# A change to a kernel

A Trainium2 kernel in raw Bass. Each change is traced through the code before it is run; then its result is given, and at the end why.

## The inputs

From the reference program:

~~~python
D_MODEL = 1024
BATCH = 1
SEQ = 256
DEPTH = 1
CHUNK = 64
CONV_A_GROUPS = 8
CONV_A_GROUP_DIM = D_MODEL // 16
CONV_A_DIM = CONV_A_GROUPS * CONV_A_GROUP_DIM
CONV_A_WIDTH = 3
DN_HEADS = 4
DN_HEAD_DIM = D_MODEL // 8
DN_DIM = DN_HEADS * DN_HEAD_DIM
DN_CONV_WIDTH = 4
MIX_DIM = CONV_A_DIM + DN_DIM
IN_PROJ_DIM = 3 * CONV_A_DIM + 4 * DN_DIM + 2 * DN_HEADS
N_GROUPS = 4
EXPERTS_PER_GROUP = 8
N_EXPERTS = N_GROUPS * EXPERTS_PER_GROUP
TOP_K = 2
EXPERT_FF = D_MODEL // 2
MOE_BLOCK = 128
EPS = 1e-6
DEPTH_2 = 2
N_EVEN = (DEPTH_2 + 1) // 2
N_ODD = DEPTH_2 // 2
RET_HEADS = 4
RET_DV = D_MODEL // 2 // RET_HEADS
RET_DK = RET_DV
ROPE_BASE = 10000.0
GLA_HEADS = 4
GLA_DV = D_MODEL // 2 // GLA_HEADS
GLA_DK = GLA_DV // 2
GLA_RANK = 16
GLA_TAU = 16.0
AB_IN = sum(AB_SIZES)
HGRN_DK = 128
HGRN_HEADS = D_MODEL // HGRN_DK
HGRN_DV = D_MODEL // HGRN_HEADS
C_IN = 4 * D_MODEL
D_FF = ((8 * D_MODEL // 3 + 255) // 256) * 256
N_EXPERTS_2 = 8
_drawn_inputs = setup_inputs
def setup_inputs(seed=0):
    out = dict(first_inputs(seed))
    for name, value in second_inputs(seed + 1).items():
        if name != "x":
            out[name + "_2"] = value
    return out
def setup_inputs(seed=0):
    import zlib
    import numpy as np
    out = dict(_drawn_inputs(seed))
    spreads = {}
    factors = {'norm_mix_g_2': 2.91,
     'norm_ffn_g_2': 9.13,
     'final_norm_g_2': 8.076,
     'gla_b_a2_2': 4.074,
     'ret_norm_g_2': 22.853,
     'gla_norm_g_2': 8.0,
     'hgrn_lb_logits_2': 8.0,
     'hgrn_norm_g_2': 30.417}
    for name, (base, spread) in spreads.items():
        noise = np.random.default_rng([zlib.crc32(name.encode()), seed]).standard_normal(out[name].shape)
        drawn = base * np.exp(spread * noise) if base else spread * noise
        out[name] = __import__('jax').numpy.asarray(drawn.astype(out[name].dtype))
    for name, factor in factors.items():
        out[name] = (out[name] * factor).astype(out[name].dtype)
    return out
~~~

## The kernel

This version passes the check below. Parts that the changes do not touch are left out, as marked.

~~~python
from contextlib import ExitStack
import concourse.bass as bass
from concourse import mybir
import numpy as np
F32 = mybir.dt.float32
F32R = mybir.dt.float32r
I32 = mybir.dt.int32
ALU = mybir.AluOpType
ACT = mybir.ActivationFunctionType
AX_X = mybir.AxisListType.X
EXP_LN = "natural_log_exp_and_others"
P = 128
T = 256
NT = T // P
D = 1024
KC = D // P
# ... lines 17 to 23 left out
SLOTS2, CHUNK = 16, 2048
# ... lines 25 to 27 left out
LOADS2 = ([("g", 0, k) for k in range(8)] + [("u", 0, k) for k in range(8)] + [("g", 1, k) for k in range(8)]
# ... lines 29 to 31 left out
LEVELS = (32, 16, 8, 4, 2, 1)
# ... lines 33 to 52 left out
_SMALL = [("mix_g", 8), ("ffn_g", 8), ("final_g", 8), ("mix2_g", 16), ("ffn2_g", 16), ("final2_g", 8),
# ... lines 54 to 94 left out
class Steps:
    def __init__(self, sem, label, known, found):
        self.sem, self.label, self.known, self.found, self.n = sem, label, known, found, 0
    def step(self):
        self.n += 1
        return self.sem, 1
# ... lines 101 to 103 left out
    def at(self, what):
        return self.sem, self.known[self.label, what] if self.known else 1
    def last(self, back=0):
        return self.sem, self.n - back
def program(nc, known, A):
    found = {}
    ctx = ExitStack()
    with ctx:
        def sb(name, shape, dt=F32):
            return ctx.enter_context(nc.sbuf_tensor(name, shape, dt))
        def sem(name):
            return ctx.enter_context(nc.semaphore(name))
        def steps(label):
            return Steps(sem(label), label, known, found)
        def two_views(name, shape, cuts):
            with ExitStack() as parts:
                rounded = [parts.enter_context(nc.sbuf_tensor(f"{name}_r{n}", [P, size], F32R))
                           for n, size in enumerate(cuts)]
# ... lines 122 to 138 left out
        before = consts[:, C_BEFORE:C_BEFORE + P]
        def level_mask(n):
            return consts[:, C_LEVEL + n * P:C_LEVEL + (n + 1) * P]
        def param(name, n=1, at=0):
            return small[:, SMALL[name] + at:SMALL[name] + at + n]
# ... lines 144 to 153 left out
        def bank(b, n=1):
            return psum[:, b:b + n, :].rearrange("p b c -> p (b c)")
# ... lines 156 to 165 left out
        loaded_small = sem("loaded_small")
        loaded_consts = sem("loaded_consts")
        loaded_x = [sem(f"loaded_x_{r}") for r in range(4)]
        landed = {part: [sem(f"{part}_landed_{s}") for s in range(SLOTS)]
                  for part in ("one", "two")}
        gate_landed = [[sem(f"moe1_gate_landed_{x}_{half}") for half in range(2)] for x in range(2)]
        up_landed = [[[sem(f"moe1_up_landed_{p}_{x}_{half}") for half in range(2)] for x in range(2)] for p in range(2)]
        down_landed = [sem(f"moe1_down_landed_{where}") for where in ("even", "odd", "second")]
        loaded_positions = sem("loaded_positions")
        out_written = sem("out_written")
        stages = ("mix1", "route1", "mix2", "ffn", "hgrn", "route2", "final")
# ... lines 177 to 181 left out
        for m in ("moe1", "moe2"):
            moe_sems[m] = {w: sem(f"{m}_{w}") for w in (
                "gate_done", "up_done", "silu_done", "hidden_done", "hiddenT_done", "hiddenT_kept",
                "down_done", "y_kept", "shareT_done", "shareT_kept", "spread_done", "spread_added",
                "gathered", "gathered_kept", "pick_ready", "share_ready", "start")}
        moe2_used, y_lo_kept, share_summed = sem("moe2_used"), sem("moe2_y_lo_kept"), sem("moe2_share_summed")
        landed2 = [sem(f"moe2_landed_{s}") for s in range(SLOTS2)]
        def cols(w, c0, n=512):
            return w[:, c0:c0 + n].rearrange("(k p) n -> p k n", p=P), KC, n
        def rows(w, r0, k):
            return w[r0:r0 + k * P, :].rearrange("(k p) n -> p k n", p=P), k, D
        w_in, w_out = A["w_in"][0], A["w_out"][0]
        ab_in, ab_out = A["ab_w_in_2"][0], A["ab_w_out_2"][0]
        c_in, c_out = A["c_w_in_2"][0], A["c_w_out_2"][0]
# ... lines 196 to 214 left out
        def piece(part, name):
            n = order[part].index(name)
# ... lines 217 to 220 left out
        def slot_of(part, name):
            return order[part].index(name) % DENSE_SLOTS
# ... lines 223 to 229 left out
        PAIRS = NE1 // 2
# ... lines 231 to 234 left out
        hi_at = 2400 + NT * D + 3584 + 768 + 560 + 1024
        def chunk(at):
            n = at % SLOTS2
            if n < 2 * SLOTS:
                return ring[:, SLOT_ORDER[n // 2], n % 2 * CHUNK:(n % 2 + 1) * CHUNK]
            return carve(hi_at + (n - 2 * SLOTS) * CHUNK, CHUNK)
        def two_chunks(at):
# ... lines 242 to 250 stand in the diff
        a_pos = carve(tail_at + HC * 8, T).bitcast(I32)
        gate_at = [ring[:, x, :] for x in range(2)]
        up_at = [[ring[:, SLOTS - 1, :], carve(11424, PIECE)], [ring[:, 2, :], ring[:, 3, :]]]
# ... lines 254 to 256 left out
        def _(sp):
# ... lines 258 to 260 left out
            def send(view, slot, landed_sem):
                src, k, n = view
                sp.dma_start(ring[:, slot, 0:k * n].rearrange("p (k n) -> p k n", n=n), src)\
                    .then_inc(landed_sem, 16)
            def send_part(part, pieces, wait_before=None, after_first=None):
                for n, (name, view) in enumerate(pieces):
# ... lines 267 to 275 left out
                    if name.startswith("ffn_gu"):
                        for half, (src, k, w) in enumerate(view):
                            sp.dma_start(ring[:, slot, :].rearrange("p (k a n) -> p k a n", a=2, n=256)[:, :, half, :],
                                         src).then_inc(landed[part][slot], 16)
# ... lines 280 to 282 left out
            def send_half(w, to, landed_sem, half):
                w = w.rearrange("e (p k) n -> p (e k) n", p=P)
                at = slice(half * HALF, (half + 1) * HALF)
                sp.dma_start(to[:, at].rearrange("p (k n) -> p k n", n=FF1), w[:, 4 * half:4 * half + 4, :])\
# ... lines 287 to 291 left out
            def send_down(e, where):
                sp.dma_start(down_at[where].rearrange("p (k n) -> p k n", n=D),
# ... lines 294 to 317 left out
            with sp.Fori(1, trips1) as j:
                sp.reg_alu(this_reg, j, PAIRS // 2 - 1, op=ALU.add)
                sp.reg_alu(this_reg, this_reg, PAIRS // 2 - 1, op=ALU.bitwise_and)
                sp.reg_alu(next_reg, j, PAIRS // 2 - 1, op=ALU.bitwise_and)
                this, following = (sp.snap(r, min_val=0, max_val=PAIRS // 2 - 1) for r in (this_reg, next_reg))
                for p in range(2):
                    second = [sp.snap((this * 4 + (2 + x)) if p == 0 else (following * 4 + x), min_val=0, max_val=NE1 - 1)
                              for x in range(2)]
                    third = [sp.snap(following * 4 + (2 * p + x), min_val=0, max_val=NE1 - 1) for x in range(2)]
# ... lines 327 to 345 left out
            def positions():
                sp.wait_ge(moe_sems["moe1"]["spread_added"], trips1 * 8 + 1)
                sp.dma_start(a_pos, A["positions"]).then_inc(loaded_positions, 16)
            send_part("two", TWO, after_moe1, positions)
            def moe2_load(e, at):
                what, b, n = LOADS2[at]
                c0, Q = BLOCKS2[b]
                e = slice(e, e + 1) if isinstance(e, int) else bass.ds(e, 1)
                if what == "d":
                    size = Q // P * D
                    r0 = c0 + n * Q
                    src = wd2[e, r0:r0 + Q, :].rearrange("e (p c) n -> p (e c n)", p=P)
                    to = two_chunks(at)
                else:
# ... lines 360 to 366 stand in the diff
                    moe2_load(0, at)
            sp.wait_ge(*V["hgrn"].at("x_out3"))
            for at in range(2 * SLOTS, SLOTS2):
                moe2_load(0, at)
            def moe2_loads(i, e, first=0):
                for at in range(first, len(LOADS2)):
                    if LOADS2[at] is JOINED:
                        continue
                    behind = at + 1 if LOADS2[at][0] == "d" else at
                    sp.wait_ge(moe2_used, i * len(LOADS2) + (behind + 1 - SLOTS2))
                    moe2_load(e, at)
            moe2_loads(0, 0, SLOTS2)
# ... lines 379 to 387 left out
            for half, name in enumerate(("h1", "h")):
                sp.wait_ge(*V["final"].at(name))
# ... lines 390 to 392 left out
        SQ = carve(0, KC * T)
# ... lines 394 to 400 left out
        def norm_scalar(act, st, waits):
# ... lines 402 to 404 left out
            nc.scalar.activation(RSTD, bank(7)[:, 0:T], ACT.Ln, bias=eps_col, scale=1.0 / D).then_inc(*s.step())
# ... lines 406 to 411 left out
        def norm_tensor(pe, st, r, sq=SQ):
            pe.wait_ge(*S[st].at(f"n_sq{r}"))
            for k in (2 * r, 2 * r + 1):
                mm = nc.tensor.matmul(bank(7)[:, 0:T], ones[:, :], sq[:, k * T:(k + 1) * T],
                                      start=(k == 0), stop=(k == KC - 1))
            if r == 3:
                mm.then_inc(*E[st].step())
                E[st].name("n_sum")
        def with_gain(dve, st, gain, r, ready):
            dve.wait_ge(*ready)
            nc.vector.tensor_tensor(quarter(hT, r), quarter(xT, r),
                                    gain[:, 2 * r:2 * r + 2].unsqueeze(2).to_broadcast([P, 2, T]), ALU.mult)\
                .then_inc(*V[st].step())
            V[st].name(f"gain{r}")
        def normed(dve, st, after=lambda r: None):
# ... lines 427 to 447 left out
        def round_next(act, st, part, names, name, half):
            after = names[names.index(name) + 1]
            if not after.startswith("out"):
                weights_hi_of(act, st, part, after, (2 * half, 2 * half + 1), before=name)
# ... lines 452 to 483 left out
        def weights_hi_of(act, st, part, name, quarters, before=None):
# ... lines 485 to 576 left out
        class OutProjection:
            def __init__(self, pe, st, part, tag, src, early, waits):
                self.pe, self.st, self.part, self.tag, self.early, self.done = pe, st, part, tag, early, 0
                self.src = src.rearrange("p (k t) -> p k t", t=T)
                self.waits = waits
            def block(self, b, chunks, first):
                wt, _, _ = piece(self.part, f"{self.tag}_{b // 4}")
                w = wt.rearrange("p (k n) -> p k n", n=512)
                for k in chunks:
                    mm = nc.tensor.matmul(bank(b // 2)[:, (b % 2) * T:(b % 2 + 1) * T],
                                          w[:, k, (b % 4) * P:(b % 4 + 1) * P], self.src[:, k, :],
# ... lines 588 to 602 left out
            def finish(self, ready, following, warm=0):
# ... lines 604 to 607 left out
                for b in range(8):
                    mm = self.block(b, late, False)
                    if b % 2:
                        mm.then_inc(*E[self.st].step())
                        E[self.st].name(f"{self.tag}_{b // 4}_{b % 4 // 2}")
                        if b > 1:
                            following(b // 2 - 1)
# ... lines 615 to 618 left out
        def free_by(st, names, name, marks):
            n = names.index(name)
# ... lines 621 to 647 left out
        def mixer1_tensor(pe):
# ... lines 649 to 652 left out
            for r in range(4):
                norm_tensor(pe, st, r)
# ... lines 655 to 658 left out
            tail = param("tail1", 64).rearrange("p (k n) -> p k n", n=8)
# ... lines 660 to 818 left out
        def mixer1_scalar(act):
# ... lines 820 to 825 left out
            nc.scalar.activation(RSTD, bank(7)[:, 0:T], ACT.Ln, bias=eps_col, scale=1.0 / D).then_inc(*s.step())
# ... lines 827 to 832 left out
            def gates():
# ... lines 834 to 838 left out
                nc.scalar.activation(m1_g[:, 96:100], param("a_log", 4), ACT.Exp).then_inc(*s.step())
                s.name("gates")
            def keep(name, out, func=ACT.Copy, parts=range(2)):
                b0 = 2 * (PROJ1.index(name) % 2)
                for half in parts:
# ... lines 844 to 856 left out
            keep("a_c", lambda half: two(m1_ac, half), parts=(0,))
# ... lines 858 to 938 left out
        def mixer1_vector(dve):
# ... lines 940 to 966 left out
            nc.vector.tensor_scalar(gcol["t0"], gcol["t0"], 1e37, 1.0, ALU.min, ALU.add).then_inc(*v.step())
# ... lines 968 to 975 left out
            for n, w in enumerate("qkv"):
                for half in range(2):
                    dve.wait_ge(*s.at(f"{w}_{half}"))
                for tap in range(4):
                    for b in range(4):
# ... lines 981 to 986 left out
                        else:
                            dve.wait_ge(*v.last(3))
                            nc.vector.scalar_tensor_tensor(out, m1_convin[:, blk, tap:tap + T], wt, out,
                                                           ALU.mult, ALU.add).then_inc(*v.step())
# ... lines 991 to 1022 left out
            for tap in range(3):
                for b in range(4):
# ... lines 1025 to 1027 left out
                    else:
                        dve.wait_ge(*v.last(3))
                        nc.vector.scalar_tensor_tensor(y[:, b, :], m1_ahx[:, b, tap:tap + T], w, y[:, b, :],
                                                       ALU.mult, ALU.add).then_inc(*v.step())
# ... lines 1032 to 1096 left out
            for c in range(NCH):
# ... lines 1098 to 1104 left out
                if c < NCH - 1:
# ... lines 1106 to 1108 left out
                    for h in range(H4):
# ... lines 1110 to 1112 left out
                        else:
                            nc.vector.scalar_tensor_tensor(m1_S[c % 2][:, hs], m1_S[(c - 1) % 2][:, hs],
                                                           m1_g[:, 100 + 4 * h + c:101 + 4 * h + c], bank(5)[:, hs],
                                                           ALU.mult, ALU.add).then_inc(*v.step())
# ... lines 1117 to 1120 left out
            nc.vector.scalar_tensor_tensor(yb, bank(6, 2), param("dn_g"), m1_X, ALU.mult, ALU.mult).then_inc(*v.step())
# ... lines 1122 to 1125 left out
        def add_residual(dve, st, tag, following, gain):
            for r in range(4):
                dve.wait_ge(*E[st].at(f"{tag}_{r // 2}_{r % 2}"))
                x = quarter(xT, r)
                nc.vector.tensor_tensor(x, x, bank(r).rearrange("p (b t) -> p b t", t=T), ALU.add)\
                    .then_inc(*V[st].step())
                V[st].name(f"x_{tag}_{r}")
                with_gain(dve, following, gain, r, V[st].last())
# ... lines 1134 to 1136 left out
        r_hrow = carve(2400, NT * D)
        r_base = 2400 + NT * D
# ... lines 1139 to 1147 left out
        class Moe:
            def __init__(self, name, st, part, per, slots, experts, units, groups, gain, router, cell, tables):
# ... lines 1150 to 1156 left out
                self.sem = moe_sems[name]
# ... lines 1158 to 1165 left out
            def banks(self, u):
                return (0, 1) if u % 2 == 0 else (4, 5)
        M1 = Moe("moe1", "route1", "moe1", 2, C1, NE1, 1, 4, param("ffn_g", 8), param("router1", 288), 0,
                 r_base + 1024)
        M2 = Moe("moe2", "route2", "moe2", 1, C2, NE2, 1, 0, param("ffn2_g", 8, 8), param("router2", 64), 1,
                 r_base - 560)
        def pick_first(dve, m, slots):
            dve.sem_inc(m.sem["pick_ready"], 1 if m.groups else 5)
# ... lines 1174 to 1179 left out
            ins.then_inc(m.sem["pick_ready"], 1)
# ... lines 1181 to 1224 left out
        def route_scalar(act, m, waits):
# ... lines 1226 to 1231 left out
            nc.scalar.activation(rstd, bank(0)[:, 128:144], ACT.Ln, bias=eps_col, scale=1.0 / D).then_inc(*s.step())
# ... lines 1233 to 1236 left out
            for half in range(2):
                for t in range(NT):
                    act.wait_ge(*e.at(f"hrow{t}{half}"))
                    row = r_hrow[:, t * D:(t + 1) * D]
# ... lines 1241 to 1257 left out
        def route_vector(dve, m):
# ... lines 1259 to 1284 left out
            if g:
# ... lines 1286 to 1296 left out
                do(nc.vector.tensor_scalar(oneg, oneg, BIG, -BIG, ALU.mult, ALU.add))
                for t in range(NT):
                    lt = e4[:, t, g:g + n].rearrange("p (g c) -> p g c", g=g)
                    sel = oneg[:, t, :].unsqueeze(2).to_broadcast([P, g, n // g])
                    do(nc.vector.tensor_tensor(lt, lt, sel, ALU.add))
# ... lines 1302 to 1307 left out
            do(nc.vector.scalar_tensor_tensor(ex, one1, -4 * BIG, ex, ALU.mult, ALU.add))
            first_of_max(ex, top2, cand, best, one2, n)
            do(nc.vector.tensor_tensor(both, one1, one2, ALU.add))
# ... lines 1311 to 1318 left out
            for t in range(NT):
                do(nc.vector.scalar_tensor_tensor(w[:, 600 + t * n:600 + (t + 1) * n],
                                                  bank(1)[:, 64 * t:64 * t + n], 1.0, both[:, t, :],
                                                  ALU.add, ALU.mult))
            do(nc.vector.tensor_scalar(g2, g2, -1.0, None, ALU.add))
# ... lines 1324 to 1326 left out
            def gate_values():
                dve.wait_ge(*s.at("eexp"))
                do(nc.vector.tensor_scalar(w[:, 530:532], w[:, 520:522], 1.0, None, ALU.add))
# ... lines 1330 to 1336 left out
                do(nc.vector.tensor_tensor(gt, gt, one2, ALU.add))
            if not g:
                gate_values()
            if g:
                for t in range(NT):
                    do(nc.vector.scalar_tensor_tensor(m.by_pass(m.slot)[:, t], numbers.unsqueeze(2).to_broadcast([P, m.passes, n]),
                                                      -float(m.slots), g2[:, t, :].unsqueeze(1).to_broadcast([P, m.passes, n]),
                                                      ALU.mult, ALU.add))
# ... lines 1345 to 1348 left out
            else:
# ... lines 1350 to 1356 left out
                do(nc.vector.scalar_tensor_tensor(key, tokens_of, 8.0, consts[:, C_KEY:C_KEY + n],
                                                  ALU.mult, ALU.add))
# ... lines 1359 to 1380 left out
            if g:
                nc.vector.tensor_scalar(m.cell, w[0:1, 540:541], float(m.iters), float(m.iters - 1), ALU.mult, ALU.add)\
                    .then_inc(*v.step())
            else:
                nc.vector.tensor_scalar(m.cell, w[0:1, 540:541], 1.0, float(m.iters), ALU.add, ALU.mult)\
# ... lines 1386 to 1397 left out
        def moe_tensor(pe, m):
            sem_, per, C = m.sem, m.per, m.slots
            s, v = S[m.st], V[m.st]
            def gather(i):
                pe.wait_ge(sem_["pick_ready"], i + 2)
                pe.wait_ge(sem_["gathered_kept"], i + 1)
                for k in range(KC):
                    for t in range(NT):
                        mm = nc.tensor.matmul(bank(7)[:, k * PC:(k + 1) * PC],
                                              r_hrow[:, t * D + k * P:t * D + (k + 1) * P],
# ... lines 1408 to 1425 left out
            def share_transposed(i, shares=1):
                pe.wait_ge(sem_["share_ready"], i + 1 + shares)
                pe.wait_ge(sem_["spread_added"], i * 4 + 1)
# ... lines 1429 to 1431 left out
            def spread_back(i, y=q_y, sharesT=q_shareT, outputs=1):
                pe.wait_ge(sem_["y_kept"], i + outputs)
                pe.wait_ge(sem_["shareT_kept"], i + 2)
                for r in range(4):
                    if r >= 2:
                        pe.wait_ge(sem_["spread_added"], i * 4 + r)
                    for j in range(2):
                        k = 2 * r + j
                        mm = nc.tensor.matmul(bank(5 - r % 2)[:, j * T:(j + 1) * T], y[:, k * P:(k + 1) * P],
                                              sharesT, start=True, stop=True)
                    mm.then_inc(sem_["spread_done"], 1)
            def down(j, p):
# ... lines 1444 to 1449 left out
                w = [at.rearrange("p (f n) -> p f n", n=D) for at in (down_at[p], down_at[2])]
# ... lines 1451 to 1470 left out
            def pair(j, p):
                if not isinstance(j, int) or p:
                    share_transposed(j * 2 + p)
                    spread_back(j * 2 + p)
# ... lines 1475 to 1487 left out
            spread_back(last * 2 + 1, x_y, x_shareT, 3)
        def moe_scalar(act, m):
            sem_ = m.sem
# ... lines 1491 to 1545 left out
        def moe_vector(dve, m):
            sem_, per, C = m.sem, m.per, m.slots
# ... lines 1548 to 1570 left out
            def add_spread(i, after=lambda r: None):
                for r in range(4):
                    dve.wait_ge(sem_["spread_done"], i * 4 + r + 2)
                    x = xT[:, 2 * r:2 * r + 2, :]
                    nc.vector.tensor_tensor(x, x, bank(5 - r % 2).rearrange("p (b t) -> p b t", t=T), ALU.add)\
                        .then_inc(sem_["spread_added"], 1)
                    after(r)
            for w, first in (("share_ready", 2), ("hidden_done", 1), ("spread_added", 5)):
# ... lines 1579 to 1583 left out
            def pair(i):
# ... lines 1585 to 1589 left out
                if not isinstance(i, int) or i:
                    add_spread(i)
# ... lines 1592 to 1604 left out
            nc.vector.tensor_tensor(n_gain[:, 0:KC], param("final_g", 8), param("mix2_g", 8), ALU.mult)\
# ... lines 1606 to 1608 left out
            nc.vector.tensor_tensor(weights[:, :, 4:8], param("final_g", 8).unsqueeze(2).to_broadcast([P, KC, 4]),
                                    param("final_g", 8).unsqueeze(2).to_broadcast([P, KC, 4]), ALU.mult)\
                .then_inc(*V["mix2"].step())
            nc.vector.memset(n_weights[:, 64:96], 0.0).then_inc(*V["mix2"].step())
            for at in range(32, P, 32):
                nc.vector.tensor_copy(param("gla_w", 256)[at:at + 16, :], param("gla_w", 256)[0:16, :])\
                    .then_inc(*V["mix2"].step())
            V["mix2"].name("n_weights")
            dve.wait_ge(*V["mix2"].last())
            dve.wait_ge(sem_["down_done"], n + 2)
            nc.vector.tensor_copy(x_y[PC:2 * PC, 512:1024], bank(2)[PC:2 * PC, :]).then_inc(sem_["y_kept"], 1)
# ... lines 1620 to 1625 stand in the diff
        z_picks = carve_r(0, NT * WIDE)
        z_pick_one = carve_r(8032, 256)
        z_hrow = (hT_r[0][:, :], carve_r(2400, NT * D))
        z_y = (carve_r(1024, D), carve_r(o_y, D))
# ... lines 1630 to 1679 left out
        def moe2_tensor(pe):
            m = M2
            sem_ = m.sem
            e, s, v = E[m.st], S[m.st], V[m.st]
            def gather_first():
                pe.wait_ge(sem_["pick_ready"], 6)
                for r in range(2):
                    for k in range(4 * r, 4 * r + 4):
                        for t in range(NT):
                            mm = nc.tensor.matmul(bank(gather_bank(0) + r)[:, (k % 4) * C2:(k % 4 + 1) * C2],
                                                  r_hrow[:, t * D + k * P:t * D + (k + 1) * P],
                                                  x_pick[:, t * C2:(t + 1) * C2], start=(t == 0), stop=(t == NT - 1))
                    mm.then_inc(sem_["gathered"], 1)
            def gather_one(i):
                pe.wait_ge(sem_["pick_ready"], i + 2)
                for r in range(2):
                    for k in range(4 * r, 4 * r + 4):
                        for t in range(NT):
                            for n in range(2):
                                mm = nc.tensor.matmul(bank(gather_bank(i) + r)[:, (k % 4) * C2:(k % 4) * C2 + MAIN],
                                                      z_hrow[n][:, t * D + k * P:t * D + (k + 1) * P],
# ... lines 1701 to 1703 left out
            def gather_group(i, parts):
# ... lines 1705 to 1707 left out
                for r in parts:
                    if r == 3:
                        pe.wait_ge(sem_["gathered_kept"], gathered_at(first, 0))
                    for k in (2 * r, 2 * r + 1):
                        for t in range(NT):
                            for n in range(2):
                                mm = nc.tensor.matmul(bank(3 + r % 3)[:, k % 2 * WIDE:(k % 2 + 1) * WIDE],
                                                      z_hrow[n][:, t * D + k * P:t * D + (k + 1) * P],
# ... lines 1716 to 1718 left out
            def gate_or_up(i, what, b, ks):
                Q = BLOCKS2[b][1]
                b0 = 0 if what == "g" else 3
                for k in ks:
                    at = LOADS2.index((what, b, k))
                    pe.wait_ge(*moe2_landed(i, at))
# ... lines 1725 to 1736 left out
                                                  w[:, q * Q:(q + 1) * Q], start=(k == 0), stop=(k == KC - 1))
                    mm.then_inc(moe2_used, 1)
            def share_transposed(i):
                pe.wait_ge(sem_["share_ready"], i + 2)
# ... lines 1741 to 1762 stand in the diff
                pe.wait_ge(sem_["hidden_done"], i * 2 + b + 2)
                for j in range(3 if is_large(i) else 2):
                    for c in range(Q // P):
                        mm = nc.tensor.transpose(bank(b0 + j)[:, c * P:(c + 1) * P],
                                                 z_hid[:, j * 512 + c * P:j * 512 + (c + 1) * P], eye)
                mm.then_inc(sem_["hiddenT_done"], 1)
            def down(i, b, quarters):
                Q = BLOCKS2[b][1]
                n_c = Q // P
# ... lines 1772 to 1781 stand in the diff
                            return w[:, flat:flat + n]
                        for tile in range(4):
                            half, a = tile // 2, tile % 2
# ... lines 1785 to 1796 left out
            def item(i):
# ... lines 1798 to 1802 left out
                if has_previous(i):
                    spread_back(i, looped=not isinstance(i, int))
                gate_or_up(i, "g", 0, range(4, 8))
                pe.wait_ge(sem_["spread_added"], i * 4 + 5)
# ... lines 1807 to 1826 left out
                down(i, 1, (2, 3))
            for w, first in (("shareT_done", 2), ("spread_done", 5), ("gathered", 5), ("hiddenT_done", 1)):
                pe.sem_inc(sem_[w], first)
            pe.wait_ge(*s.at("hrow"))
# ... lines 1831 to 1840 stand in the diff
            m = M2
            sem_ = m.sem
            v = V[m.st]
            def silu(i, b):
                Q = BLOCKS2[b][1]
# ... lines 1846 to 1863 left out
            def keep_hidden(i, b):
                Q = BLOCKS2[b][1]
# ... lines 1866 to 1870 left out
            def keep_y(i):
                act.wait_ge(moe2_used, (i + 1) * len(LOADS2))
                act.wait_ge(sem_["spread_done"], i * 4 + 5)
                act.wait_ge(sem_["shareT_kept"], i + 3)
                for half in range(2):
                    for to, from_, by in y_parts(i, half):
                        ins = nc.scalar.activation(z_y[0][to], from_, ACT.Copy, scale=by)
# ... lines 1878 to 1894 left out
        def moe2_pool(pool):
            m = M2
            pool.wait_ge(*S[m.st].at("hrow_hi"))
            pool.wait_ge(m.sem["gathered"], gathered_at(0, 1))
# ... lines 1899 to 1901 left out
        def moe2_vector(dve):
            m = M2
            sem_ = m.sem
# ... lines 1905 to 1931 left out
            def hidden(i, b):
                Q = BLOCKS2[b][1]
                dve.wait_ge(sem_["silu_done"], i * 2 + b + 2)
                dve.wait_ge(*gate_up_used(i, "u", b))
                dve.wait_ge(sem_["hiddenT_done"], i * 2 + b + 1)
                for j in range(3 if is_large(i) else 2):
                    at = slice(j * 512, j * 512 + Q)
# ... lines 1939 to 1951 stand in the diff
                nc.vector.tensor_scalar(z_sel, bank(5)[:, 0:T], 0.0, None, ALU.is_gt)
                dve.wait_ge(share_summed, i)
                for q in range(4):
                    nc.vector.tensor_copy(z_gate_more[q * MORE:(q + 1) * MORE, :], z_gate[MAIN:C2, :])
                nc.vector.tensor_copy(z_gate_upper[MAIN:2 * MAIN, :], z_gate[0:MAIN, :])\
                    .then_inc(sem_["shareT_kept"], 1)
            def keep_y(i):
                dve.wait_ge(sem_["shareT_kept"], i + 3)
                for half in range(2):
                    dve.wait_ge(sem_["y_kept"], i * 2 + (half + 1))
                    for to, from_, by in y_parts(i, half):
                        ins = nc.vector.scalar_tensor_tensor(z_y[1][to], from_, by, z_y[0][to].bitcast(F32),
                                                             ALU.mult, ALU.subtract)
                    ins.then_inc(y_lo_kept, 1)
            def item(i):
# ... lines 1967 to 1972 left out
                if has_previous(i):
                    add_spread(i)
# ... lines 1975 to 1979 left out
            for w, first in (("share_ready", 2), ("hidden_done", 1), ("spread_added", 5), ("shareT_kept", 2)):
                dve.sem_inc(sem_[w], first)
            dve.sem_inc(y_lo_kept, 1)
            nc.vector.memset(x_share, 0.0).then_inc(sem_["start"], 1)
# ... lines 1984 to 1991 stand in the diff
        c_S = [carve(HC * 7, 512), carve(HC * 7 + 512, 512)]
        y_cat = carve(HC * 8, KC * T)
        c_small = carve(HC * 20, 128)
        c_decay = c_small[:, 0:16]
# ... lines 1996 to 2021 left out
        def older(ap, size):
            return ap.rearrange("p (b i) -> p b i", i=2 * size)[:, :, 0:size]
        def newer(ap, size):
            return ap.rearrange("p (b i) -> p b i", i=2 * size)[:, :, size:2 * size]
# ... lines 2026 to 2035 left out
        def bank_of(use):
            return 4 + 2 * (BANK_USES.index(use) % 2)
        def wait_for_bank(pe, x, use):
            at = BANK_USES.index(use)
# ... lines 2040 to 2076 left out
        def gated_difference(dve, x, n):
            v = V[x.st]
            size = LEVELS[n - 1]
            w = x.w[n % 2]
            edge = x.g.rearrange("p (b i) -> p b i", i=2 * size)[:, :, size - 1:size]\
                .to_broadcast([P, x.N // (2 * size), size])
            nc.vector.tensor_tensor(older(w, size), edge, older(x.g, size), ALU.subtract).then_inc(*v.step())
            nc.vector.tensor_tensor(newer(w, size), newer(x.g, size), edge, ALU.subtract).then_inc(*v.step())
# ... lines 2085 to 2090 left out
        def gated_vector_round(dve, x, n, between=lambda: None):
# ... lines 2092 to 2105 left out
            size = LEVELS[n - 1]
# ... lines 2107 to 2111 left out
            if x.padded:
                masked_queries(dve, x, w, q, lambda ap: newer(ap, size))
            else:
                nc.vector.tensor_tensor(newer(q, size), newer(x.q, size), newer(w, size), ALU.mult).then_inc(*v.step())
            nc.vector.tensor_tensor(older(k, size), older(x.k, size), older(w, size), ALU.mult).then_inc(*v.step())
# ... lines 2117 to 2134 left out
        def take_scores(dve, x, n):
# ... lines 2136 to 2140 left out
            else:
                dve.wait_ge(*v.at(f"{x.tag}taken{n - 1}"))
                size = LEVELS[n - 1]
                mask = newer(level_mask(n - 1), size).bitcast(I32).unsqueeze(1)\
                    .to_broadcast([P, 8, P // (2 * size), size])
                at, new = (newer(ap, size).rearrange("p (n b) i -> p n b i", n=8) for ap in (c_AT, bank(b0, 2)))
# ... lines 2147 to 2207 left out
        def attend_vector(dve, x, decay, meanwhile=None, between=lambda c: None):
            e, s, v, tag = E[x.st], S[x.st], V[x.st], x.tag
            for c in range(NCH - 1):
# ... lines 2211 to 2216 left out
                for h in range(H4):
# ... lines 2218 to 2220 left out
                    else:
                        nc.vector.scalar_tensor_tensor(c_S[c % 2][:, hs], c_S[(c - 1) % 2][:, hs], decay(h, c),
                                                       bank(4 + c % 2)[:, hs], ALU.mult, ALU.add)\
# ... lines 2224 to 2248 left out
        def keep_banks(act, st, name, names, base, out, func=ACT.Copy, scale=1.0, parts=range(2)):
            e, s = E[st], S[st]
            b0 = 2 * ((base + names.index(name)) % 2)
            for half in parts:
# ... lines 2253 to 2264 left out
        GLA = Gated("mix2", "b", 2, b_q, b_k, b_g, b_v, b_gate, y_cat[:, HC:2 * HC], param("gla_g"))
        RET = Gated("mix2", "a", 4, a_q, a_k, None, a_v, a_gate, y_cat[:, 0:HC], param("ret_g"))
        m_raw = [carve_r(11424 + KC * T * n, KC * T).rearrange("p (k t) -> p k t", t=T) for n in range(2)]
        def mixer2_tensor(pe):
# ... lines 2269 to 2344 left out
            for b in range(2):
                mm = nc.tensor.matmul(bank(7)[:, b * T:(b + 1) * T], param("gla_w", 256)[:, b * P:(b + 1) * P],
# ... lines 2347 to 2379 left out
            out.finish(v.at("ay"), lambda r: norm_tensor(pe, "ffn", r))
        def mixer2_scalar(act, waits):
# ... lines 2382 to 2397 left out
            nc.scalar.activation(first.rearrange("p (t n) -> p t n", n=8)[:, :, 0:4], sums[:, :, 0:4], ACT.Ln,
                                 bias=eps_col, scale=1.0 / D).then_inc(*s.step())
# ... lines 2400 to 2409 left out
            nc.scalar.activation(second.rearrange("p (t n) -> p t n", n=8)[:, :, 0:4],
                                 second.rearrange("p (t n) -> p t n", n=8)[:, :, 0:4], ACT.Ln, bias=eps_col,
                                 scale=1.0 / D).then_inc(*s.step())
# ... lines 2413 to 2440 left out
            for name, out, kw in (("aq", a_q, {}), ("ak", a_k, {"scale": float(P) ** -0.5}), ("bg", b_gate, {})):
                for part in range(2):
                    gated_scalar_round(act, GLA, n)
                    keep(name, halves(out), parts=(part,), **kw)
# ... lines 2445 to 2453 left out
            keep("ag", halves(a_gate), parts=(0,))
            attend_scalar(act, GLA)
            keep("ag", halves(a_gate), parts=(1,))
# ... lines 2457 to 2469 left out
        def mixer2_vector(dve):
# ... lines 2471 to 2543 left out
            nc.vector.tensor_scalar(a_turn, a_turn, float(np.pi / 2), None, ALU.add).then_inc(*v.step())
# ... lines 2545 to 2581 left out
        def cumulate(dve, x):
            v = V[x.st]
            for c in range(x.N // CH):
                g = x.g[:, c * CH:(c + 1) * CH]
                nc.vector.tensor_tensor_scan(g, ones[:, 0:CH], g, 0.0, ALU.mult, ALU.add).then_inc(*v.step())
# ... lines 2587 to 2677 left out
        def ffn_scalar(act):
            st = "ffn"
            e, s, v = E[st], S[st], V[st]
            def split(n):
                src, _, hi, landed_at, _ = ffn_unit(n)
# ... lines 2683 to 2685 left out
                nc.scalar.activation(hi, src, ACT.Copy).then_inc(*s.step())
# ... lines 2687 to 2693 left out
            def after(what, c):
                if what == "g":
                    act.wait_ge(*e.at(f"ffn_gu{c}_0"))
                    if c >= 2:
                        act.wait_ge(*v.at(f"hid{c - 2}"))
                    if c == 0:
                        act.wait_ge(*v.at("gate_scaled"))
                    nc.scalar.activation(f_silu[c % 2], bank(2 * (c % 2)) if c else f_silu[0], ACT.Silu)\
                        .then_inc(*s.step())
                    s.name(f"silu{c}")
                    if c:
                        hidden_hi(c - 1)
                elif what == "u" and c == FFC - 1:
                    hidden_hi(c)
# ... lines 2708 to 2718 left out
            nc.scalar.activation(RSTD, bank(7)[:, 0:T], ACT.Ln, bias=eps_col, scale=1.0 / D).then_inc(*s.step())
# ... lines 2720 to 2724 left out
        def ffn_weights_lo(dve, n):
            src, lo, hi, _, _ = ffn_unit(n)
            dve.wait_ge(*S["ffn"].at(f"w_hi{n}"))
            nc.vector.tensor_tensor(lo, src, hi.bitcast(F32), ALU.subtract).then_inc(*V["ffn"].step())
            V["ffn"].name(f"w_lo{n}")
        def ffn_vector(dve):
# ... lines 2731 to 2747 left out
            def after(what, c):
                if what == "u":
                    dve.wait_ge(*s.at(f"silu{c}"))
                    dve.wait_ge(*e.at(f"ffn_gu{c}_1"))
                    if c >= 2:
                        dve.wait_ge(*v.at(f"hid_lo{c - 2}"))
                    nc.vector.tensor_tensor(f_hid[c % 2], f_silu[c % 2], bank(2 * (c % 2) + 1), ALU.mult)\
                        .then_inc(*v.step())
                    if c == 0:
                        dve.wait_ge(*v.last())
                        scaled(f_hid[0], f_hid[0])
                    v.name(f"hid{c}")
                if what == "g" and c == 0:
                    dve.wait_ge(*e.at("ffn_gu0_0"))
                    scaled(f_silu[0], bank(0))
                    v.name("gate_scaled")
                if what == "g" and c:
                    hidden_lo(c - 1)
                elif what == "u" and c == FFC - 1:
                    hidden_lo(c)
# ... lines 2768 to 2822 left out
        def hgrn_scalar(act):
# ... lines 2824 to 2837 left out
            nc.scalar.activation(RSTD, bank(7)[:, 0:T], ACT.Ln, bias=eps_col, scale=1.0 / D).then_inc(*s.step())
# ... lines 2839 to 2993 left out
            norm_tensor(pe, "final", 3)
        def final_scalar(act, waits):
            act.preload_act_table_set(EXP_LN)
            norm_scalar(act, "final", waits)
# ... lines 2998 to 3011 left out
        def _(act):
# ... lines 3013 to 3015 left out
            mixer2_scalar(act, [(moe_sems["moe1"]["spread_added"], n * 4 + x) for x in range(2, 6)])
# ... lines 3017 to 3020 left out
            final_scalar(act, [(moe_sems["moe2"]["spread_added"], n * 4 + x) for x in range(2, 6)])
# ... lines 3022 to 3039 left out
def laid_out(inputs):
# ... lines 3041 to 3050 left out
    parts = {
# ... lines 3052 to 3084 left out
~~~

## The check

Each version is built for the chip and then run in the instruction-level simulator with its race detector on. The run must end, and the outputs must be finite and agree with the reference within bounds. A version can fail by a data race, a semaphore race, a deadlock, NaN or inf, wrong values, a read of memory that it has not written, or a refusal by the build. The simulator fills memory that was never written with NaN and refuses most reads of bytes that still belong to an earlier tile.

## Change 1, to the kernel above

~~~diff
--- before.py
+++ after.py
@@ -242,9 +242,11 @@
             n = at % SLOTS2
             assert n % 2 == 0
             return ring[:, SLOT_ORDER[n // 2], :] if n < 2 * SLOTS else carve(hi_at, 2 * CHUNK)
-        def moe2_landed(i, at):
+        LAST2 = LOADS2.index(("d", 1, 3))
+        def moe2_landed(i, at, whole=True):
             mine = [n for n, load in enumerate(LOADS2) if load is not JOINED and n % SLOTS2 == at % SLOTS2]
-            return landed2[at % SLOTS2], i * (16 * len(mine)) + 16 * (1 + mine.index(at))
+            parts = len(mine) + (at % SLOTS2 == LAST2 % SLOTS2)
+            return landed2[at % SLOTS2], i * (16 * parts) + 16 * (1 + mine.index(at) + (at == LAST2 and whole))
         tail_at = HC * 10
         n_first, n_second, n_gain = (carve(tail_at + HC * 9 + T + 64 * n, 64) for n in range(3))
         n_weights = carve(tail_at + HC * 9 + T + 192, 96)
@@ -360,7 +362,11 @@
                     size = 4 * Q
                     src = (wg2 if what == "g" else wu2)[e, n * P:(n + 1) * P, c0:c0 + size].rearrange("e p n -> p (e n)")
                     to = chunk(at)
-                sp.dma_start(to[:, 0:size], src).then_inc(landed2[at % SLOTS2], 16)
+                if at == LAST2:
+                    sp.dma_start(to[:, 0:2 * D], src[:, 0:2 * D]).then_inc(landed2[at % SLOTS2], 16)
+                    sp.dma_start(to[:, 2 * D:size], src[:, 2 * D:size]).then_inc(landed2[at % SLOTS2], 16)
+                else:
+                    sp.dma_start(to[:, 0:size], src).then_inc(landed2[at % SLOTS2], 16)
             for n, slot in enumerate(SLOT_ORDER):
                 sp.wait_ge(*piece_used(last_in("two", slot) if slot < DENSE_SLOTS else "hg1"))
                 for at in (2 * n, 2 * n + 1):
@@ -1620,6 +1626,7 @@
             dve.wait_ge(sem_["spread_added"], n * 4 + 1)
             add_spread(n, lambda r: with_gain(dve, "mix2", n_gain, r, (sem_["spread_added"], n * 4 + r + 2)))
         MAIN, MORE = 64, 32
+        FINAL_BANKS = (3, 4, 0, 1)
         TOGETHER = {0: (1, 2, 3), 3: (4, 5, 6)}
         WIDE = 256
         z_Xg = carve(o_Xg, KC * WIDE)
@@ -1741,22 +1748,21 @@
                 for t in range(NT):
                     mm = nc.tensor.transpose(bank(5)[:, t * P:(t + 1) * P], x_share[:, t * P:(t + 1) * P], eye)
                 mm.then_inc(sem_["shareT_done"], 1)
-            def spread_back(i, following=lambda r: None, looped=False):
+            def spread_back(i, looped=False, final=False):
                 pe.wait_ge(sem_["shareT_kept"], i + 2)
                 K = C2 if looped or is_large(i - 1) else MAIN
                 for r in range(4):
                     if r % 2 == 0:
                         pe.wait_ge(y_lo_kept, i * 2 + r // 2)
-                    if r >= 2:
+                    if r >= 2 and not final:
                         pe.wait_ge(sem_["spread_added"], i * 4 + r)
                     for j in range(2):
                         k = 2 * r + j
                         for n in range(2):
-                            mm = nc.tensor.matmul(bank(3 + r % 2)[:, j * T:(j + 1) * T],
+                            mm = nc.tensor.matmul(bank(FINAL_BANKS[r] if final else 3 + r % 2)[:, j * T:(j + 1) * T],
                                                   z_y[n][0:K, k * P:(k + 1) * P], z_sel[0:K, :],
                                                   start=(n == 0), stop=(n == 1))
                     mm.then_inc(sem_["spread_done"], 1)
-                    following(r)
             def hidden_transposed(i, b):
                 Q = BLOCKS2[b][1]
                 b0 = 3 if b == 0 else 0
@@ -1772,10 +1778,12 @@
                 pe.wait_ge(sem_["hiddenT_kept"], i * 2 + b + 2)
                 for q in quarters:
                     at = LOADS2.index(("d", b, q))
-                    pe.wait_ge(*moe2_landed(i, at))
+                    pe.wait_ge(*moe2_landed(i, at, at != LAST2))
                     w = two_chunks(at)
                     h, j = q // 2, q % 2
                     for c in range(n_c):
+                        if at == LAST2 and c == 2:
+                            pe.wait_ge(*moe2_landed(i, at))
                         first, last = b == 0 and q == 0 and c == 0, b == 1 and q == 3 and c == n_c - 1
                         def rows_of(half, n0, n):
                             flat = c * D + half * 512 + n0
@@ -1831,10 +1839,9 @@
             gather_first()
             n = moe2_items(pe, item)
             keep_warm(2, 7)
-            def final_sums(r):
-                if r >= 1:
-                    norm_tensor(pe, "final", r - 1)
-            spread_back(n, final_sums)
+            spread_back(n, final=True)
+            for r in range(3):
+                norm_tensor(pe, "final", r)
         def gate_up_used(i, what, b):
             return moe2_used, i * len(LOADS2) + LOADS2.index((what, b, KC - 1)) + 1
         def moe2_scalar(act):
@@ -1939,13 +1946,12 @@
                     ins = nc.vector.tensor_tensor(by_chunk(z_hid[:, at], Q), by_chunk(z_silu[:, at], Q),
                                                   by_row(bank(3 + j)[:, 0:Q], Q), ALU.mult)
                 ins.then_inc(sem_["hidden_done"], 1)
-            def add_spread(i, after=lambda r: None):
+            def add_spread(i, banks=(3, 4, 3, 4)):
                 for r in range(4):
                     dve.wait_ge(sem_["spread_done"], i * 4 + r + 2)
                     x = xT[:, 2 * r:2 * r + 2, :]
-                    nc.vector.tensor_tensor(x, x, bank(3 + r % 2).rearrange("p (b t) -> p b t", t=T), ALU.add)\
+                    nc.vector.tensor_tensor(x, x, bank(banks[r]).rearrange("p (b t) -> p b t", t=T), ALU.add)\
                         .then_inc(sem_["spread_added"], 1)
-                    after(r)
             def keep_share(i):
                 dve.wait_ge(sem_["shareT_done"], i + 2)
                 nc.vector.reduce_sum(z_gate, bank(5)[:, 0:T], AX_X).then_inc(share_summed, 1)
@@ -1984,8 +1990,9 @@
             dve.wait_ge(sem_["start"], 1)
             n = moe2_items(dve, item)
             dve.wait_ge(sem_["spread_added"], n * 4 + 1)
-            add_spread(n, lambda r: with_gain(dve, "final", param("final2_g", 8), r,
-                                              (sem_["spread_added"], n * 4 + r + 2)))
+            add_spread(n, FINAL_BANKS)
+            for r in range(4):
+                with_gain(dve, "final", param("final2_g", 8), r, (sem_["spread_added"], n * 4 + r + 2))
         c_w = [carve(0, HC), carve(HC, HC)]
         c_qt, c_kt, c_AT = (carve(HC * n, HC) for n in (2, 3, 4))
         c_kd = [carve(HC * 5, HC), carve(HC * 6, HC)]
~~~

### Trace

1. Hunks in the diff's order.
- `LAST2` and `moe2_landed(i, at, whole=True)`: changes the counts awaited on `landed2[LAST2 % SLOTS2]`.
- `moe2_load`: the load `("d", 1, 3)` becomes two DMAs into `two_chunks(at)`, columns 0 to 2048 and 2048 to `size`, both adding 16 to the same semaphore.
- `FINAL_BANKS = (3, 4, 0, 1)`: a new constant.
- `spread_back`: `following` is dropped and `final` added. With `final`, r = 2, 3 write PSUM banks 0 and 1 without waiting on `spread_added`.
- `down`: for `LAST2` the first wait is `whole=False`, and a second wait stands at c == 2.
- `moe2_tensor` tail: `norm_tensor` for r = 0, 1, 2 now follows the whole spread.
- `add_spread`: takes banks and loses `after`.
- `moe2_vector` tail: the four adds come first, then the four `with_gain` calls.

2. Count arithmetic on the split load. `mine` lists the loads of one slot, and `("d", 1, 3)` is the final entry of its slot if it is the final load. With m = `len(mine)`, that slot receives 16(m+1) per item, and `parts` is m+1. Loads before it in the slot wait for 16(1+index). `LAST2` waits for 16m with `whole=False` and 16(m+1) otherwise. For item 1 the base is 16(m+1). For example, with m = 4 the waits in item 0 are 16, 32, 48, then 64 and 80; item 1's first load waits for 96. Other slots have `parts` = m as before, because the added boolean is 0. Totals balance, so no wait is unreachable.

3. Are the bytes split where the consumer splits them? For a d load, `size = Q // P * D`, and column c*D starts chunk c. The first DMA ends at 2*D, which covers c = 0 and 1; `flat = c * D + half * 512 + n0` stays inside chunk c. The second wait stands before any use of c == 2. This needs `n_c` of at least 3; `BLOCKS2` is in a left-out line. Given that, the split matches the partition layout on both sides, since `src` is already `p (e c n)`.

4. What meets the first wait? The issuing lines are
`sp.dma_start(to[:, 0:2 * D], src[:, 0:2 * D]).then_inc(landed2[at % SLOTS2], 16)` and at once
`sp.dma_start(to[:, 2 * D:size], src[:, 2 * D:size]).then_inc(landed2[at % SLOTS2], 16)`.
No wait stands between them, so both are in flight on one semaphore. PE waits for base + 16m, which is meant to say that the first half landed. Just before, the semaphore holds base + 16(m-1), since the preceding load of the slot was consumed before reuse. From there 32 single increments can arrive, 16 from each DMA, in any mixture.

5. Could the queue order make the first 16 belong to the first DMA? Both are issued from SP. The Trainium skill's DMA page states that completion is not FIFO per issuing engine: the up to 16 engines finish independently, and each posts its own increment. It also warns specifically that with two DMAs in flight sharing one semaphore, the wait for the first count can pass before the first DMA has fully landed, because early completions of the second fill it. With 128 partitions, k is 16: engines 0 to 7 may have finished both DMAs while 8 to 15 have finished neither, giving 16 increments. PE would then read unlanded rows in c = 0 and 1. So the `whole=False` wait can be met by different increments. This is a semaphore race, and the matmul read behind it is not truly ordered.

6. Does other double use of a semaphore have the same shape? The `ffn_gu` halves share `landed[part][slot]`, but their wait lines are not printed. In contrast `gate_landed[x][half]` and `up_landed` hold one semaphore per half. The second wait, at c == 2, needs all 32 increments and is sound. Only the intermediate wait is exposed.

7. Does anything else guard the first half? Refilling the slot is gated by `sp.wait_ge(moe2_used, ...)` before `moe2_load`, which protects the earlier contents, not the landing. Between the two `dma_start` lines there is nothing, so nothing guards it.

8. Final banks: can r = 2 write bank 0 while somebody still reads it? `y_lo_kept` starts with 1 and gets 2 per item, so after item n-1 half 0 gives 2n and half 1 gives 2n+1. r = 0 waits for 2n; r = 2 waits for `i * 2 + r // 2` = 2n+1. The vector step of half 1 is behind `y_kept` of ScalarE's half 1, so both engines' y reads are finished by then. The earlier use of bank 0 as hidden transpose is read before `hiddenT_kept`, which `down` awaited. Bank 0 and bank 1 are therefore free, as far as the printed lines show; the gather and y bank maps are left out.

9. Adds against writes: `banks[r]` is 3, 4, 0, 1 on VectorE and `FINAL_BANKS[r]` is the same on TensorE. `add_spread` waits for `spread_done` at `i * 4 + r + 2`. PE has moved to another bank by then, so no bank is shared. Bank 3 and bank 4 are not rewritten in the final spread, so the dropped `spread_added` wait has nothing left to protect.

10. SQ overlaps `z_y[0]`: SQ is carve 0 to 2048, and `carve_r(1024, D)` is 1024 to 2048. If, as `quarter` suggests, square r writes columns 512r to 512r+512, then r = 2 overwrites y columns 0 to 511, used by spreads 0 and 1, and r = 3 overwrites 512 to 1023, used by spreads 2 and 3. Square r follows add r through the `spread_added` waits given to `final_scalar`, and add r follows spread r. MATMULs complete in program order, so each part is finished with.

11. Can the later `norm_tensor` calls deadlock? They wait on `n_sq{r}`, which needs add r, which needs spread r, all now issued earlier. `with_gain` waits on `spread_added` from adds already issued ahead of it. Step counts of `V["final"]` and `E["final"]` keep their order. The loop calls to `spread_back` use `looped=` by keyword, so the new signature fits.

12. Weighing: the bank change and the regrouped tail close on `y_lo_kept`, `spread_done` and `spread_added`. The split load does not: two unordered DMAs increment one semaphore, and a wait asks for half of the sum. A detector for waits that different increments can meet would be expected to report it at this load; stale reads by the matmul are the consequence of the same fault. The forecast is a semaphore race.

Verdict before the run: it fails with a semaphore race (chance of passing: 10 in 100).

### Result

The version failed with a semaphore race.

~~~text
SemaphoreRace: PE (I-8455) waits for semaphore $216 moe2_landed_14 >= 48, which can be met by SP (I-409) (incremented it to 48) and also by SP (I-410) (incremented it to 64): on hardware the wait may pass after either.
~~~

## Trying a fix

Steps 4 and 5 found this: moe2_landed_14 >= 48 is the `whole=False` wait, 16m with m = 3, and SP's I-409 and I-410 are the two halves, reaching 48 and 64. The second half needs its own semaphore, keeping the split and both PE waits.

~~~diff
--- before.py
+++ after.py
@@ -187,4 +187,5 @@
         moe2_used, y_lo_kept, share_summed = sem("moe2_used"), sem("moe2_y_lo_kept"), sem("moe2_share_summed")
         landed2 = [sem(f"moe2_landed_{s}") for s in range(SLOTS2)]
+        landed2_rest = sem("moe2_landed_rest")
         def cols(w, c0, n=512):
             return w[:, c0:c0 + n].rearrange("(k p) n -> p k n", p=P), KC, n
@@ -244,8 +245,7 @@
             return ring[:, SLOT_ORDER[n // 2], :] if n < 2 * SLOTS else carve(hi_at, 2 * CHUNK)
         LAST2 = LOADS2.index(("d", 1, 3))
-        def moe2_landed(i, at, whole=True):
+        def moe2_landed(i, at):
             mine = [n for n, load in enumerate(LOADS2) if load is not JOINED and n % SLOTS2 == at % SLOTS2]
-            parts = len(mine) + (at % SLOTS2 == LAST2 % SLOTS2)
-            return landed2[at % SLOTS2], i * (16 * parts) + 16 * (1 + mine.index(at) + (at == LAST2 and whole))
+            return landed2[at % SLOTS2], i * (16 * len(mine)) + 16 * (1 + mine.index(at))
         tail_at = HC * 10
         n_first, n_second, n_gain = (carve(tail_at + HC * 9 + T + 64 * n, 64) for n in range(3))
@@ -365,5 +365,5 @@
                 if at == LAST2:
                     sp.dma_start(to[:, 0:2 * D], src[:, 0:2 * D]).then_inc(landed2[at % SLOTS2], 16)
-                    sp.dma_start(to[:, 2 * D:size], src[:, 2 * D:size]).then_inc(landed2[at % SLOTS2], 16)
+                    sp.dma_start(to[:, 2 * D:size], src[:, 2 * D:size]).then_inc(landed2_rest, 16)
                 else:
                     sp.dma_start(to[:, 0:size], src).then_inc(landed2[at % SLOTS2], 16)
@@ -1779,10 +1779,10 @@
                 for q in quarters:
                     at = LOADS2.index(("d", b, q))
-                    pe.wait_ge(*moe2_landed(i, at, at != LAST2))
+                    pe.wait_ge(*moe2_landed(i, at))
                     w = two_chunks(at)
                     h, j = q // 2, q % 2
                     for c in range(n_c):
                         if at == LAST2 and c == 2:
-                            pe.wait_ge(*moe2_landed(i, at))
+                            pe.wait_ge(landed2_rest, i * 16 + 16)
                         first, last = b == 0 and q == 0 and c == 0, b == 1 and q == 3 and c == n_c - 1
                         def rows_of(half, n0, n):
~~~

Only the first half now raises `landed2` of slot 14, to 48 in item 0, and only the second raises `landed2_rest`, to 16(i + 1). The next item's load is issued behind `moe2_used`, so neither wait can be met early. One semaphore is added, and the left-out lines may hold more than is visible. The final banks and regrouped tail were not proven by the failed run, but their waits close; a pass is likely. Chance of passing: 84 in 100.

The patched version passed the check.

The run bears out the cause: with the second half on `landed2_rest`, no race is reported and the outputs agree. It was not run on a chip. The patch cures the fault and gives up one more semaphore but no overlap between the halves. "Only the first half now raises `landed2` of slot 14" is too strong: the slot's two earlier loads raise it to 32. The final banks and the regrouped tail passed with the rest; no run tested them alone.

## Why change 1 failed

The rule is in the message, "on hardware the wait may pass after either", and in the Trainium skill's DMA page: two DMAs in flight need separate semaphores if a wait asks for one of them. Before the change each slot's semaphore had one load in flight, since the next load of the slot waited on `moe2_used`.

A chip could be harmed too (not run): the page reports stale partitions read in this pattern, in one test program on trn2.

The trace in hindsight. The forecast was right. Steps 4 and 5 decided it, and they hold. Step 2's m = 4 was only an example; the message's counts give m = 3, so slot 14 waits for 16, 32, 48 and 64 in item 0, and item 1's first for 80. Step 3 rested on the left-out `BLOCKS2` for `n_c`, step 8 on unprinted bank maps, and step 10 on the unprinted `quarter` and `carve_r`. The patched version keeps the split, the final banks and the regrouped tail and passes, which settles those doubts as far as the check goes. Step 6's `ffn_gu` waits stay unprinted.

To carry over. When two DMAs that can be in flight together increment one semaphore, as the parts of a split load do here, check whether any wait asks for less than their full sum. An increment that the wait does not count must be ordered after the wait, or after the increments that it counts. Where it is ordered after neither, give the second DMA its own semaphore, or order it so.
